# A change to a kernel

A Trainium2 kernel in raw Bass. Each change is traced through the code before it is run; then its result is given, and at the end why.

## The inputs

From the reference program:

~~~python
D_MODEL = 1024
BATCH = 1
SEQ = 256
DEPTH = 2
MIX_WIDTH = D_MODEL
ATT_WIDTH = MIX_WIDTH // 2
FOURIER_WIDTH = MIX_WIDTH - ATT_WIDTH
N_HEADS = 8
HEAD_DIM = ATT_WIDTH // (2 * N_HEADS)
V_HEAD_DIM = 2 * HEAD_DIM
N_FGROUPS = 4
FGROUP_DIM = FOURIER_WIDTH // N_FGROUPS
IN_COLS = 3 * ATT_WIDTH + FOURIER_WIDTH
D_FF = ((8 * D_MODEL + 3 * 256 - 1) // (3 * 256)) * 256
Q_BLOCK = 128
LN_EPS = 1e-5
SUBLN_EPS = 1e-5
ALPHA = (2.0 * DEPTH) ** 0.25
BETA = (8.0 * DEPTH) ** -0.25
LAMBDA_STD = 0.1
DEPTH_2 = 1
N_ATTN_HEADS = 8
HEAD_DIM_2 = 64
ATTN_WIDTH = N_ATTN_HEADS * HEAD_DIM_2
N_CONV_GROUPS = 8
CONV_GROUP_DIM = 64
CONV_WIDTH = N_CONV_GROUPS * CONV_GROUP_DIM
CONV_KSIZE = 3
D_FF_2 = 2816
N_SUBLAYERS = 3
N_MOD = 3
EPS = 1e-6
FFN_RES_WEIGHT = 0.5
MIX_IN_WIDTH = 3 * CONV_WIDTH + 3 * ATTN_WIDTH + 2 * D_MODEL
_drawn_inputs = setup_inputs
def setup_inputs(seed=0):
    out = dict(first_inputs(seed))
    for name, value in second_inputs(seed + 1).items():
        if name != "x":
            out[name + "_2"] = value
    return out
def setup_inputs(seed=0):
    import zlib
    import numpy as np
    out = dict(_drawn_inputs(seed))
    spreads = {}
    factors = {'ln_in_g': 4.515,
     'ln_in_b': 3.253,
     'lam_params': 4.548,
     'subln_g': 8.0,
     'b_f': 8.0,
     'ln1_g': 3.511,
     'ln1_b': 3.409,
     'ln2_g': 3.604,
     'ln2_b': 3.498,
     'norm1_g_2': 8.0,
     'norm2_g_2': 7.262,
     'b_merge_2': 8.0,
     'norm3_g_2': 64.0,
     'final_g_2': 7.961,
     'w_attn_out_2': 3.144}
    for name, (base, spread) in spreads.items():
        noise = np.random.default_rng([zlib.crc32(name.encode()), seed]).standard_normal(out[name].shape)
        drawn = base * np.exp(spread * noise) if base else spread * noise
        out[name] = __import__('jax').numpy.asarray(drawn.astype(out[name].dtype))
    for name, factor in factors.items():
        out[name] = (out[name] * factor).astype(out[name].dtype)
    return out
~~~

## The kernel

This version passes the check below. Parts that the changes do not touch are left out, as marked.

~~~python
import math
from contextlib import ExitStack
import numpy as np
import concourse.bass as bass
from concourse import mybir
F32 = mybir.dt.float32
F32R = mybir.dt.float32r
ALU = mybir.AluOpType
ACT = mybir.ActivationFunctionType
AX_X = mybir.AxisListType.X
P = 128
S = 256
D = 1024
KT = D // P
DEPTH = 2
# ... lines 16 to 18 left out
VD = 64
GROUPS = 4
FF = 2816
FT = FF // (2 * P)
SLOTS = 3
CH = 2048
LAYER_CHUNKS = 8 + 4 + 3 * FT
# ... lines 26 to 29 left out
ADA_STEPS = FT - 3
MODS = 3 * KT
SHIFT_SCALE = 2 * KT
HALF = 512
ALPHA = (2.0 * DEPTH) ** 0.25
LN_EPS = 1e-5
SUBLN_EPS = 1e-5
RMS_EPS = 1e-6
LN1_G, LN1_B, LN2_G, LN2_B, B_F, SUBLN, ONE_MINUS_LI, LAM_INIT, LAM_ROWS = 0, 8, 16, 24, 32, 36, 37, 38, 39
LAYER_COLS = LAM_ROWS + 4 * HD
LNI_G, LNI_B, C_COL, B_ADA, NORM_G, B_MERGE, CONV_W = 0, 8, 16, 24, 96, 120, 136
COMMON_COLS = CONV_W + 12
IDENT, TRI, ONES, MASK, DFT_S, DFT_C, DIST, Q_SCALE = 0, 128, 256, 384, 768, 1024, 1280, 1792
CONST_COLS = Q_SCALE + 4
LN_ROWS, GATE_ROWS, FINAL_ROW = 0, 10, 13
WORK = 10888
COS = S // 2 + 1
HUGE = 3.0e38
V0, V1, Q0, K0, Q1, K1, U0, U1, O0, G0 = 0, 1, 2, 3, 4, 5, 6, 7, 8, 12
def fused_blocks(nc, x, stream, ada, w_f, layer_params, common_params, rows, consts32, out):
    with ExitStack() as ctx:
        def sb(name, shape, dt=F32):
            return ctx.enter_context(nc.sbuf_tensor(name, shape, dt))
        def sem(name):
            return ctx.enter_context(nc.semaphore(name))
# ... lines 55 to 60 left out
        gate_rows = sb("gate_rows", [P, 3, D])
        x_full = sb("x_full", [P, 4, S])
        x_parts = sb("x_parts", [P, KT, 2, S], F32R)
        x_hi, x_lo = x_parts[:, :, 0, :], x_parts[:, :, 1, :]
        mix_hi = sb("mix_hi", [P, KT, S], F32R)
        mix_lo = sb("mix_lo", [P, KT, S], F32R)
# ... lines 67 to 70 left out
        tri_r = sb("tri_r", [P, P], F32R)
        lp = [sb(f"lp{l}", [P, LAYER_COLS]) for l in range(DEPTH)]
        cp = sb("cp", [P, COMMON_COLS])
        c_act = sb("c_act", [P, KT])
        mods = sb("mods", [P, 72])
        gains = sb("gains", [P, 3, KT])
        small = sb("small", [P, 224])
        hid_hi = sb("hid_hi", [P, 2, S], F32R)
        hid_lo = sb("hid_lo", [P, 2, S], F32R)
        hid_hi2 = sb("hid_hi2", [P, 2, S], F32R)
        hid_lo2 = sb("hid_lo2", [P, 2, S], F32R)
        work = sb("work", [P, WORK])
        used = [0]
        def view(n, **dims):
            at = used[0]
# ... lines 86 to 132 left out
        ident = c32[:, IDENT:IDENT + P]
# ... lines 134 to 140 left out
        neg_max = small[:, 0:12].rearrange("p (b c m) -> p b c m", b=3, c=2)
        inv_sums, ratios = small[:, 12:14], small[:, 14:16]
        lam_sum, lam_exp, neg_lam, subg = small[:, 16:18], small[:, 18:20], small[:, 20:21], small[:, 21:22]
        head_eps, head_var, head_rstd = (small[:, a:a + 16].rearrange("p (f a) -> p f a", f=2) for a in (24, 40, 56))
        head_ms = small[:, 72:88].rearrange("p (f a) -> p f a", f=2)
        sums = small[:, 160:192].rearrange("p (h c m) -> p h c m", h=HEADS, c=2)
        bn = small[:, 88:112].rearrange("p (b s) -> p b s", b=4)
        moments = small[:, 112:116].rearrange("p (m a) -> p m a", m=2)
        spread = small[:, 116:118]
# ... lines 150 to 155 stand in the diff
        B = [banks[:, i, :] for i in range(8)]
        GATE, UP = banks[:, 0:2, :], banks[:, 2:4, :]
# ... lines 158 to 163 stand in the diff
        chunk_done = sem("chunk_done")
        consts_landed = sem("consts_landed")
        ident_landed = sem("ident_landed")
        common_landed = sem("common_landed")
# ... lines 168 to 174 left out
        gate_rows_landed = sem("gate_rows_landed")
# ... lines 176 to 185 left out
        mods_step = sem("mods_step")
        proj_evac = sem("proj_evac")
        res_bank = sem("res_bank")
        gated = sem("gated")
        summed = sem("summed")
        bn_done = sem("bn_done")
# ... lines 192 to 197 stand in the diff
        first_z_ready = sem("first_z_ready")
        y_ready = sem("y_ready")
        z_ready = sem("z_ready")
# ... lines 201 to 206 stand in the diff
        h_ready = sem("h_ready")
        gate_rest_kept = sem("gate_rest_kept")
        gate_ready = sem("gate_ready")
# ... lines 210 to 214 left out
        hid_ready = sem("hid_ready")
# ... lines 216 to 275 left out
        def back(n):
            return n if n < 2 * DEPTH else n - 1
        def half_of(n, m):
            return 2 * n + m if n not in (4, 5) else 4 + n + 2 * m
# ... lines 280 to 285 stand in the diff
        MIX_T = (DEPTH * LAYER_CHUNKS + 3 * FT) // SLOTS
        FFN1_T = DEPTH * LAYER_CHUNKS // SLOTS
        assert LAYER_CHUNKS % SLOTS == 0 and (3 * FT) % SLOTS == 0
        LT = LAYER_CHUNKS // SLOTS
        block = ctx.enter_context(nc.Block())
        @block.sync
        def _(sp):
            for b in range(4):
                sp.dma_start(h[:, b // 2, b % 2 * HALF:(b % 2 + 1) * HALF],
                             x[b // 2 * P:(b // 2 + 1) * P, b % 2 * HALF:(b % 2 + 1) * HALF]).then_inc(x_landed[b], 16)
# ... lines 296 to 316 left out
        def _(pool):
# ... lines 318 to 322 left out
            def load_gain_rows(n):
                for a in range(2):
                    pool.dma_start(gain_rows[:, a, :], rows[LN_ROWS + 2 * n + a:LN_ROWS + 2 * n + a + 1, :]
                                   .broadcast_to([P, D])).then_inc(gain_rows_landed, 16)
            def residual_stream(n, chunks):
                pool.wait_ge(gain_rows_landed, 32 * n + 32)
                pool.wait_ge(x_ready, 8 * n + 8)
                pool.wait_ge(lo_ready, chunks)
                pool.wait_ge(z_ready, Z_MADE[n + 1])
                pool.wait_ge(first_z_ready, 2 * n + 2)
                for b in range(4):
                    cols = slice(b % 2 * HALF, (b % 2 + 1) * HALF)
                    nc.gpsimd.tensor_tensor(h[:, b // 2, cols], z[:, b // 2, cols], gain_rows[:, 0, cols], ALU.mult)\
                        .then_inc(h_scaled, 1)
                for b in range(4):
                    cols = slice(b % 2 * HALF, (b % 2 + 1) * HALF)
                    pool.wait_ge(h_scaled, 4 * n + b + 1)
                    nc.gpsimd.tensor_tensor(h[:, b // 2, cols], h[:, b // 2, cols], gain_rows[:, 1, cols], ALU.add)\
                        .then_inc(h_ready, 1)
                pool.wait_ge(h_ready, 4 * n + 4)
# ... lines 343 to 347 left out
            def ada_tiles(f):
                first = ADA_STEPS * f
                pool.dma_start(ada_raw, ada[first]).then_inc(ada_landed, 16)
# ... lines 351 to 355 left out
            nc.gpsimd.memset(ones_r[:, :].bitcast(F32), 1.0).then_inc(ones_ready, 1)
# ... lines 357 to 370 stand in the diff
                residual_stream(2 * l + 1, 3 * LT * l + G0 + 3)
                load_gain_rows(2 * l + 2)
# ... lines 373 to 385 left out
        def _(pe):
            def passes(out, wh, wl, xh, xl, natural, start, stop):
                if natural:
                    pairs = ((xh, wh), (xh, wl), (xl, wh))
                else:
                    pairs = ((wh, xh), (wh, xl), (wl, xh))
                for i, (stationary, moving) in enumerate(pairs):
                    last = nc.tensor.matmul(out, stationary, moving, start=start and i == 0,
                                            stop=stop and i == 2, skip_group_check=True)
                return last
            def projection(t, j, bank, xh, xl, ks=range(KT), order=tuple(range(KT)), natural=False, before=None):
# ... lines 397 to 399 left out
                for i in ks:
# ... lines 401 to 403 left out
                    for n in range(2):
                        cols = slice(n * P, (n + 1) * P)
# ... lines 406 to 408 left out
                        else:
                            last = passes(bank[:, n * S:(n + 1) * S], wh[:, k, cols], wl[:, k, cols], xh[:, k, :],
                                          xl[:, k, :], False, i == 0 and n == 0, i == KT - 1)
# ... lines 412 to 419 stand in the diff
                pe.wait_ge(x_ready, 8 * back(n) + k + 1)
            def split_projection(t, j, pair):
                pe.wait_ge(lo_ready, 3 * t + (j + 1))
                wh, wl = chunk(w_hi, j % SLOTS, KT), chunk(w_lo, j % SLOTS, KT)
                for k in range(KT):
                    for n in range(2):
                        cols = slice(n * P, (n + 1) * P)
                        nc.tensor.matmul(pair[:, n, :], wh[:, k, cols], x_parts[:, k, :, :].rearrange("p a n -> p (a n)"),
                                         start=k == 0, stop=False, skip_group_check=True)
                        last = nc.tensor.matmul(pair[:, n, 0:S], wl[:, k, cols], x_hi[:, k, :], start=False,
# ... lines 430 to 435 stand in the diff
                    high_row(n_in, k)
                    for part in (wh, wl):
# ... lines 438 to 444 left out
                last.then_inc(chunk_done, 1)
# ... lines 446 to 459 left out
            def token_projection(t, j, banks, c, n):
# ... lines 461 to 483 left out
                for i in range(4):
# ... lines 485 to 487 left out
                    for m in range(2):
                        last = nc.tensor.matmul(banks[m][:, :], x_hi[:, k, m * P:(m + 1) * P], wl[:, i, :],
# ... lines 490 to 496 stand in the diff
                for i in rows:
# ... lines 498 to 516 stand in the diff
                    if m == 0:
# ... lines 518 to 522 left out
                    for k in range(4 * c, 4 * c + 4):
                        if m == 1 and k in (0, 2, 4):
                            pe.wait_ge(z_ready, made + k // 2 + 1)
                        last = nc.tensor.transpose(XT[k // 2][:, k % 2 * S + m * P:k % 2 * S + (m + 1) * P],
# ... lines 527 to 539 stand in the diff
                    split_projection(t, j, GATE)
                    pe.wait_ge(up_ready, FT * f + i)
# ... lines 542 to 545 left out
                ffn_down(t, j + 4, FT * f, first=True)
                with pe.Fori(0, FT - 3) as i:
# ... lines 548 to 556 stand in the diff
                    at = SHIFT_SCALE * P + c * HALF
                    nc.tensor.matmul(pair[c][:, :], ones, ada_acc[:, at:at + HALF], start=True, stop=True)\
                        .then_inc(gates_reduced, 1)
            def sum_shifts(f):
                pe.wait_ge(ada_step, KT * ADA_STEPS * (f + 1))
                pe.wait_ge(gate_ready, FT * f + FT)
# ... lines 563 to 573 left out
            for l in range(DEPTH):
# ... lines 575 to 596 left out
                def values(h):
                    pe.wait_ge(aT_ready, 8 * l + (h + 1))
                    bank = B[2 + h // 4]
                    for m in range(2):
                        at = m * S + h % 4 * VD
                        for kk in range(2):
                            last = nc.tensor.matmul(bank[:, at:at + VD], aT_s[:, h % 2, kk, m * P:(m + 1) * P],
                                                    v_s[:, kk, h * VD:(h + 1) * VD], start=kk == 0, stop=kk == 1,
                                                    skip_group_check=True)
                    last.then_inc(o_done, 1)
                def fourier_tables(l, pair):
                    pe.wait_ge(consts_landed, 16)
                    pe.wait_ge(wf_landed, 16 * DEPTH)
                    for c, part in ((0, cos_c), (1, neg_sin_c)):
                        nc.tensor.matmul(pair[c][:, :], part, wf[l][:, :, :].rearrange("p g n -> p (g n)"),
                                         start=True, stop=True).then_inc(tables_done, 1)
                def first_token(g):
                    last = nc.tensor.matmul(B[2][:, g:g + 1], tables[:, 0, g * P:(g + 1) * P], u_s[:, g, 0:1],
# ... lines 615 to 617 left out
                def fourier_features(f):
                    pe.wait_ge(folded_ready, 4 * l + 2 * f + 2)
                    for g in (2 * f, 2 * f + 1):
                        for c in range(2):
                            at = (2 * (g % 2) + c) * P
# ... lines 623 to 644 left out
                def mixed_tile(k):
                    if k >= 4:
                        pe.wait_ge(mix_f_ready, 4 * l + (k - 3))
                    else:
# ... lines 649 to 655 stand in the diff
                for c in range(2):
# ... lines 657 to 711 left out
                mixed_row(1, 2)
# ... lines 713 to 719 stand in the diff
                    fourier_tables(1, B[0:2])
                transposes(2 * l + 1)
                if l > 0:
                    pe.wait_ge(gate_sums_kept, 2 * l)
                else:
                    pe.wait_ge(tables_kept, 4)
                ffn(t, G0, l, 2 * l + 1, True)
            sum_gates(1, B[6:8], lambda c: pe.wait_ge(summed, 4 * 3 + c + 3))
# ... lines 728 to 800 left out
            def out_projection(j, banks, xh, xl, first_tile, ready):
                pe.wait_ge(lo_ready, 3 * t + (j + 1))
                wh, wl = chunk(w_hi, (j) % SLOTS, 4), chunk(w_lo, (j) % SLOTS, 4)
                for k in range(4):
                    ready(k)
                    for n in range(4):
                        cols = slice(n * P, (n + 1) * P)
# ... lines 808 to 810 left out
                last.then_inc(chunk_done, 1)
            for j, banks in ((20, B[2:4]), (21, B[4:6])):
                out_projection(j, banks, mix_hi, mix_lo, 4, lambda k: pe.wait_ge(conv_ready, k + 1))
            for j, banks in ((22, B[6:8]), (23, B[0:2])):
                if j == 23:
                    pe.wait_ge(proj_evac, EV + 18)
                out_projection(j, banks, mix_hi, mix_lo, 0, lambda k: pe.wait_ge(o2_ready, k + 1))
# ... lines 818 to 826 stand in the diff
        @block.scalar
        def _(act):
            def split(t, j, first=False):
                act.wait_ge(raw_landed[j % SLOTS], landed(t, j))
                if not first:
                    act.wait_ge(chunk_done, 3 * t + (j - 2))
                nc.scalar.activation(w_hi[j % SLOTS][:, :], raw[j % SLOTS][:, :], ACT.Copy).then_inc(hi_ready, 1)
# ... lines 834 to 845 stand in the diff
                    act.wait_ge(offset_ready, n + 1)
                else:
                    act.wait_ge(inv_root_ready, half_of(n, 0) + 1)
                for b in range(2):
                    cols = slice(b * HALF, (b + 1) * HALF)
                    if n < 4:
                        if n > 0:
                            act.wait_ge(summed, 4 * (n - 1) + b + 1)
                        nc.scalar.activation(z[:, 0, cols], h[:, 0, cols], ACT.Identity, bias=offset,
                                             scale=inv_root[:, 0:1]).then_inc(first_z_ready, 1)
                    else:
                        act.wait_ge(squares_done, b + 1)
                        nc.scalar.activation(z[:, 0, cols], h[:, 0, cols], ACT.Copy, scale=inv_root[:, 0:1])\
                            .then_inc(first_z_ready, 1)
# ... lines 860 to 865 stand in the diff
                        act.wait_ge(summed, 4 * (n - 2) + b + 1)
                    nc.scalar.activation(z[:, b // 2, cols], h[:, b // 2, cols], ACT.Square, scale=D ** -0.5,
                                         accum_out=squares[:, b:b + 1]).then_inc(squares_done, 1)
            def ffn(t, j, f, final=False):
                def gate_rest_out(t, j):
                    act.wait_ge(chunk_done, 3 * t + (j + 1))
                    nc.scalar.activation(gate_rest.rearrange("p (a n) -> p a n", a=2), GATE[:, :, S:2 * S], ACT.Copy)\
                        .then_inc(gate_rest_kept, 1)
                def silu(n):
                    act.wait_ge(gate_ready, n + 1)
# ... lines 876 to 1195 left out
        def _(dve):
# ... lines 1197 to 1207 left out
            def tile_of(buffer, b):
                return buffer[:, b // 2, b % 2 * HALF:(b % 2 + 1) * HALF]
            def piece_of(buffer, b, start, stop):
                return buffer[:, b // 2, b % 2 * HALF + start:b % 2 * HALF + stop]
            def bank_summed(n, b, chunks):
                if b == 3:
                    dve.wait_ge(chunk_done, chunks)
                else:
                    dve.wait_ge(res_bank, 3 * (n - 1 if n < 5 else n - 2) + b + 1)
            def layer_stats(n, b):
                m = b // 2
                nc.vector.bn_stats(bn[:, b, :], tile_of(h, b)).then_inc(bn_done, 1)
                if b % 2 == 1:
                    dve.wait_ge(bn_done, 4 * n + b + 1)
                    nc.vector.bn_aggr(moments[:, m, :], bn[:, 2 * m:2 * m + 2, :].rearrange("p a s -> p (a s)"))\
                        .then_inc(moments_ready, 1)
                    dve.wait_ge(moments_ready, 2 * n + m + 1)
                    nc.vector.tensor_scalar(spread[:, m:m + 1], moments[:, m, 1:2], LN_EPS, None, ALU.add)\
                        .then_inc(spread_ready, 1)
            def layer_residual(n, chunks, banks=range(4)):
                dve.wait_ge(h_ready, 4 * n)
                for b in banks:
                    bank_summed(n, b, chunks)
                    nc.vector.scalar_tensor_tensor(tile_of(h, b), tile_of(h, b), ALPHA, RES[b][:, :], ALU.mult,
                                                   ALU.add).then_inc(summed, 1)
                    dve.wait_ge(summed, 4 * (n - 1) + b + 1)
                    layer_stats(n, b)
                    if b == 2 and n < 2 * DEPTH:
                        first_offset(n)
            def first_offset(n):
                dve.wait_ge(inv_root_ready, 2 * n + 1)
                nc.vector.scalar_tensor_tensor(offset, moments[:, 0, 0:1], -1.0, inv_root[:, 0:1], ALU.mult, ALU.mult)\
                    .then_inc(offset_ready, 1)
            def layer_scaled(n):
                dve.wait_ge(inv_root_ready, 2 * n + 2)
# ... lines 1243 to 1288 stand in the diff
                                        cp[:, B_ADA + MODS * f:B_ADA + MODS * f + SHIFT_SCALE], ALU.add)\
                    .then_inc(ada_kept, 1)
                dve.wait_ge(ada_kept, f + 1)
                nc.vector.scalar_tensor_tensor(gains[:, f, :], mods[:, MODS * f + KT:MODS * f + 2 * KT], 1.0,
                                               cp[:, NORM_G + KT * f:NORM_G + KT * f + KT], ALU.add, ALU.mult)\
                    .then_inc(mods_step, 1)
            def keep_gates(f):
                dve.wait_ge(gate_rows_landed, 48)
# ... lines 1297 to 1370 left out
            for l in range(DEPTH):
# ... lines 1372 to 1378 stand in the diff
                    dve.wait_ge(hi_ready, 1)
                    nc.vector.tensor_tensor(w_lo[0][:, CH // 2:], raw[0][:, CH // 2:],
                                            w_hi[0][:, CH // 2:].bitcast(F32), ALU.subtract).then_inc(lo_ready, 1)
                    input_split(0, range(KT // 2, KT))
# ... lines 1383 to 1389 stand in the diff
                split(t, 3)
                dve.wait_ge(common_landed, 16)
# ... lines 1392 to 1521 left out
                mix_fourier(3)
# ... lines 1523 to 1529 stand in the diff
                if l + 1 < DEPTH:
                    layer_residual(2 * l + 2, LAYER_CHUNKS * (l + 1))
            def last_rows(m):
                for b in (2 * m, 2 * m + 1):
                    nc.vector.scalar_tensor_tensor(tile_of(z, b), tile_of(h, b), moments[:, m, 0:1],
                                                   gain_rows[:, 0, b % 2 * HALF:(b % 2 + 1) * HALF], ALU.subtract,
                                                   ALU.mult).then_inc(y_ready, 1)
                dve.wait_ge(inv_root_ready, half_of(4, m) + 1)
                for b in (2 * m, 2 * m + 1):
                    dve.wait_ge(y_ready, b + 1)
                    nc.vector.scalar_tensor_tensor(tile_of(h, b), tile_of(z, b), inv_root[:, m:m + 1],
                                                   gain_rows[:, 1, b % 2 * HALF:(b % 2 + 1) * HALF], ALU.mult,
                                                   ALU.add).then_inc(h_ready, 1)
# ... lines 1543 to 1546 left out
            layer_residual(4, LAYER_CHUNKS * DEPTH, (2,))
            sum_of_squares(5, 0)
# ... lines 1549 to 1561 stand in the diff
            split(t, 2)
# ... lines 1563 to 1648 left out
            for j, banks in ((22, B[6:8]), (23, B[0:2])):
# ... lines 1650 to 1655 left out
                for q in range(2):
# ... lines 1657 to 1659 left out
                    nc.vector.tensor_tensor(branch[:, 2 * p:2 * p + 2, :], branch[:, 2 * p:2 * p + 2, :],
                                            sig_b[:, 2 * p:2 * p + 2, :], ALU.add).then_inc(merged_done, 1)
# ... lines 1662 to 1669 left out
            split(t, 27)
# ... lines 1671 to 1677 stand in the diff
            gated_residual(8, N_CHUNKS)
            dve.wait_ge(final_row_landed, 16)
            def out_tile(b):
                m = b // 2
                dve.wait_ge(inv_root_ready, 2 * 8 + m + 1)
                nc.vector.scalar_tensor_tensor(tile_of(z, b), tile_of(h, b), inv_root[:, m:m + 1],
                                               gain_rows[:, 0, b % 2 * HALF:(b % 2 + 1) * HALF], ALU.mult,
                                               ALU.mult).then_inc(out_ready, 1)
# ... lines 1686 to 1729 left out
    chunks = []
# ... lines 1731 to 1750 left out
        rows = a["lam_params"][l]
        for at, v in ((LN1_G, a["ln1_g"][l]), (LN1_B, a["ln1_b"][l]), (LN2_G, a["ln2_g"][l]),
                      (LN2_B, a["ln2_b"][l]), (B_F, a["b_f"][l])):
# ... lines 1754 to 1761 left out
    rows = [a["ln_in_g"], a["ln_in_b"]]
# ... lines 1763 to 1782 left out
~~~

## The check

Each version is built for the chip and then run in the instruction-level simulator with its race detector on. The run must end, and the outputs must be finite and agree with the reference within bounds. A version can fail by a data race, a semaphore race, a deadlock, NaN or inf, wrong values, a read of memory that it has not written, or a refusal by the build. The simulator fills memory that was never written with NaN and refuses most reads of bytes that still belong to an earlier tile. The race detector takes semaphore waits and drains, with what follows from them, as order. Queue order serves between TensorE's matmuls and transposes, except in the row-tile case below; on another engine it does not order a compute instruction's write after an earlier compute instruction's read, whatever the distance. It also counts as data races, when nothing orders them, two engines on one PSUM bank and 32-partition quadrant, reads included; two matmuls from different row tiles of one tiling mode into one bank and quadrant; and two Pool instructions in which different Q7 cores both read or both write the same 16 partitions, the cores being counted from each operand's start partition. A wait on an engine's compute instruction covers its earlier compute instructions. Most reads of SBUF or PSUM bytes last written under another tensor's name are refused, padding included.

## Change 1, to the kernel above

~~~diff
--- before.py
+++ after.py
@@ -150,6 +150,7 @@
         inv_root = small[:, 118:120]
         neg_half = small[:, 192:200]
         squares = small[:, 124:128]
+        left_square, partial = small[:, 129:130], small[:, 130:131]
         y_bias = small[:, 132:136]
         offset = small[:, 128:129]
         banks = ctx.enter_context(nc.psum_tensor("bank", [P, 8, 512], F32))
@@ -158,6 +159,8 @@
         RES = B[4:8]
         SCORES = B[4:8]
         XT = B[2:6]
+        def copy_bank(n):
+            return B[0] if n == 5 else B[6]
         raw_landed = [sem(f"raw_landed{i}") for i in range(SLOTS)]
         hi_ready = sem("hi_ready")
         lo_ready = sem("lo_ready")
@@ -192,6 +195,12 @@
         moments_ready = sem("moments_ready")
         squares_done = sem("squares_done")
         spread_ready = sem("spread_ready")
+        left_done = sem("left_done")
+        left_gated = sem("left_gated")
+        left_added = sem("left_added")
+        left_summed = sem("left_summed")
+        left_squared = sem("left_squared")
+        partial_ready = sem("partial_ready")
         neg_half_ready = sem("neg_half_ready")
         inv_root_ready = sem("inv_root_ready")
         offset_ready = sem("offset_ready")
@@ -201,6 +210,9 @@
         transposed = sem("transposed")
         x_full_ready = sem("x_full_ready")
         x_hi_ready = sem("x_hi_ready")
+        first_hi_ready = sem("first_hi_ready")
+        first_copied = sem("first_copied")
+        first_full_ready = sem("first_full_ready")
         last_hi_ready = sem("last_hi_ready")
         x_ready = sem("x_ready")
         h_scaled = sem("h_scaled")
@@ -280,6 +292,7 @@
         FIRST_Z = {0: 0, 1: 1, 2: 2, 3: 3, 5: 4}
         Z_MADE = {0: 0, 1: 3, 2: 6, 3: 9, 4: 12, 5: 12, 6: 15, 7: 20}
         LAST_Z = ((2, 0, S), (2, S, HALF), (3, 0, HALF))
+        HALVED = (7, 8)
         CASTS = KT - 2
         def landed(t, j):
             return 16 * (t + (j // SLOTS + 1))
@@ -357,14 +370,15 @@
             pool.wait_ge(neg_half_ready, 1)
             inverse_root(0)
             pool.wait_ge(raw_landed[1], 16)
+            load_gain_rows(0)
             for l in range(DEPTH):
                 pool.dma_start(lp[l][:, :], layer_params[l]).then_inc(params_landed, 16)
-            load_gain_rows(0)
-            for i in range(3):
-                pool.dma_start(gate_rows[:, i, :], rows[GATE_ROWS + i:GATE_ROWS + i + 1, :].broadcast_to([P, D]))\
-                    .then_inc(gate_rows_landed, 16)
             for l in range(DEPTH):
-                residual_stream(2 * l, 3 * LT * l + 4)
+                residual_stream(2 * l, 3 * LT * l + (4 if l > 0 else 3))
+                if l == 0:
+                    for i in range(3):
+                        pool.dma_start(gate_rows[:, i, :], rows[GATE_ROWS + i:GATE_ROWS + i + 1, :]
+                                       .broadcast_to([P, D])).then_inc(gate_rows_landed, 16)
                 load_gain_rows(2 * l + 1)
                 head_roots(l)
                 inverse_root(2 * l + 1)
@@ -412,8 +426,10 @@
                 if ks[-1] == KT - 1:
                     last.then_inc(chunk_done, 1)
             def high_row(n, k):
-                if k < CASTS:
-                    pe.wait_ge(x_hi_ready, CASTS * back(n) + k + 1)
+                if k == 0:
+                    pe.wait_ge(first_hi_ready, back(n) + 1)
+                elif k < CASTS:
+                    pe.wait_ge(x_hi_ready, (CASTS - 1) * back(n) + k)
                 else:
                     pe.wait_ge(last_hi_ready, (KT - CASTS) * back(n) + k - CASTS + 1)
             def low_row(n, k):
@@ -430,6 +446,8 @@
                                                 stop=k == KT - 1, skip_group_check=True)
                 last.then_inc(chunk_done, 1)
             def entry_projection(t, j, pair, n_in):
+                if n_in == 5:
+                    pe.wait_ge(first_full_ready, back(5) + 1)
                 pe.wait_ge(lo_ready, 3 * t + (j + 1))
                 wh, wl = chunk(w_hi, j % SLOTS, KT), chunk(w_lo, j % SLOTS, KT)
                 for k in range(KT):
@@ -490,7 +508,7 @@
                                                 start=False, stop=k == KT - 1, skip_group_check=True)
                 last.then_inc(chunk_done, 1)
             def to_residual(t, j, source, first, before=lambda k: None, rows=range(2), banks=range(4), stop=False,
-                            say=False):
+                            part=slice(0, HALF), out=None, done=None):
                 xh, xl, tiles = source
                 pe.wait_ge(lo_ready, 3 * t + (j + 1))
                 wh, wl = chunk(w_hi, j % SLOTS, 2), chunk(w_lo, j % SLOTS, 2)
@@ -498,19 +516,28 @@
                     k = tiles[i]
                     before(k)
                     for b in banks:
-                        cols = slice(b % 2 * HALF, (b % 2 + 1) * HALF)
+                        cols = slice(b % 2 * HALF + part.start, b % 2 * HALF + part.stop)
                         tokens = slice(b // 2 * P, (b // 2 + 1) * P)
-                        last = passes(RES[b][:, :], wh[:, i, cols], wl[:, i, cols], xh[:, k, tokens],
-                                      xl[:, k, tokens], True, first and i == 0, stop and i == 1)
-                if rows[-1] == 1 and banks[-1] == 3 or say:
-                    last.then_inc(chunk_done if banks[-1] == 3 else res_bank, 1)
-            def last_to_residual(t, j, sources, before=lambda k: None, between=lambda: None):
+                        last = passes(RES[b][:, part] if out is None else out, wh[:, i, cols], wl[:, i, cols],
+                                      xh[:, k, tokens], xl[:, k, tokens], True, first and i == 0, stop and i == 1)
+                if done is not None:
+                    last.then_inc(done, 1)
+            def last_to_residual(n, t, j, sources, before=lambda k: None, between=lambda: None, spare=None):
                 to_residual(t, j, sources[0], False, before, banks=range(3))
                 between()
                 for b in range(3):
-                    to_residual(t, j + 1, sources[1], False, before, banks=(b,), stop=True, say=True)
-                to_residual(t, j, sources[0], False, banks=(3,))
-                to_residual(t, j + 1, sources[1], False, banks=(3,), stop=True)
+                    to_residual(t, j + 1, sources[1], False, before, banks=(b,), stop=True, done=res_bank)
+                if spare is None:
+                    to_residual(t, j, sources[0], False, banks=(3,), done=chunk_done)
+                    to_residual(t, j + 1, sources[1], False, banks=(3,), stop=True, done=chunk_done)
+                    return
+                left, right = slice(0, S), slice(S, HALF)
+                to_residual(t, j, sources[0], True, banks=(3,), part=left, out=spare[:, left])
+                to_residual(t, j + 1, sources[1], False, banks=(3,), stop=True, part=left, out=spare[:, left],
+                            done=left_done)
+                pe.wait_ge(left_added, HALVED.index(n) + 1)
+                to_residual(t, j, sources[0], False, banks=(3,), part=right, done=chunk_done)
+                to_residual(t, j + 1, sources[1], False, banks=(3,), stop=True, part=right, done=chunk_done)
             def transposes(n):
                 for b in range(4) if n in FIRST_Z else (0, 2, 1, 3):
                     m, c = b // 2, b % 2
@@ -527,13 +554,21 @@
                                                    z[:, m, k * P:(k + 1) * P], ident)
                         if m == 1 and k % 2 == 1:
                             last.then_inc(transposed, 1)
+                        if k == 1:
+                            last = nc.tensor.transpose(copy_bank(n)[:, m * P:(m + 1) * P], z[:, m, 0:P], ident)
+                            if m == 1:
+                                last.then_inc(first_copied, 1)
             def ffn_down(t, j, step, first=False):
                 pe.wait_ge(hid_ready, step + 1)
-                to_residual(t, j, (hid_hi, hid_lo, (0, 1)), first)
-            def last_downs(t, j, step):
+                to_residual(t, j, (hid_hi, hid_lo, (0, 1)), first, done=chunk_done)
+            def last_downs(n, t, j, step):
+                def between():
+                    pe.wait_ge(hid_ready, step + 2)
+                    if n in HALVED:
+                        pe.wait_ge(gate_ready, step + 2)
                 pe.wait_ge(hid_ready, step + 1)
-                last_to_residual(t, j, ((hid_hi, hid_lo, (0, 1)), (hid_hi2, hid_lo2, (0, 1))),
-                                 between=lambda: pe.wait_ge(hid_ready, step + 2))
+                last_to_residual(n, t, j, ((hid_hi, hid_lo, (0, 1)), (hid_hi2, hid_lo2, (0, 1))), between=between,
+                                 spare=B[0] if n in HALVED else None)
             def ffn(t, j, f, n_in, with_ada):
                 def gate_up(t, j, i):
                     pe.wait_ge(gate_ready, FT * f + i)
@@ -548,9 +583,12 @@
                     gate_up(t + i, j + 5, i + 2)
                     ffn_down(t + i, j + 7, FT * f + i + 1)
                 gate_up(t + (FT - 3), j + 5, FT - 1)
-                last_downs(t + (FT - 3), j + 7, FT * f + (FT - 2))
+                last_downs((2, 4, 6, 8)[f], t + (FT - 3), j + 7, FT * f + (FT - 2))
                 if with_ada:
                     sum_shifts(f)
+            def left_read(n, c):
+                if c == 1:
+                    pe.wait_ge(left_summed, HALVED.index(n) + 1)
             def sum_gates(f, pair, free=lambda c: None):
                 for c in range(2):
                     free(c)
@@ -649,7 +687,8 @@
                         pe.wait_ge(mix_a_ready, 2 * l + (k // 2 + 1))
                 def mixed_row(i, tile, banks=range(4)):
                     to_residual(t, O0 + i, (mix_hi, mix_lo, (tile - tile % 2, tile - tile % 2 + 1)), i == 0,
-                                mixed_tile, rows=(tile % 2,), banks=banks)
+                                mixed_tile, rows=(tile % 2,), banks=banks,
+                                done=chunk_done if tile % 2 == 1 else None)
                 transposes(2 * l)
                 if l > 0:
                     pe.wait_ge(ada_kept, l)
@@ -713,7 +752,8 @@
                 fourier_tokens(0)
                 fourier_tokens(1)
                 mixed_row(1, 3)
-                last_to_residual(t, O0 + 2, ((mix_hi, mix_lo, (4, 5)), (mix_hi, mix_lo, (6, 7))), mixed_tile)
+                last_to_residual(2 * l + 1, t, O0 + 2, ((mix_hi, mix_lo, (4, 5)), (mix_hi, mix_lo, (6, 7))),
+                                 mixed_tile)
                 if l > 0:
                     sum_gates(l - 1, B[0:2])
                 else:
@@ -818,9 +858,9 @@
             def merged(k):
                 pe.wait_ge(merged_ready, k // 2 + 1)
             for i in range(2):
-                to_residual(t, 24 + i, (x_hi, x_lo, (2 * i, 2 * i + 1)), i == 0, merged)
-            last_to_residual(t, 26, ((x_hi, x_lo, (4, 5)), (x_hi, x_lo, (6, 7))), merged)
-            sum_gates(2, B[0:2])
+                to_residual(t, 24 + i, (x_hi, x_lo, (2 * i, 2 * i + 1)), i == 0, merged, done=chunk_done)
+            last_to_residual(7, t, 26, ((x_hi, x_lo, (4, 5)), (x_hi, x_lo, (6, 7))), merged, spare=B[1])
+            sum_gates(2, B[0:2], lambda c: left_read(7, c))
             transposes(7)
             pe.wait_ge(gate_sums_kept, 6)
             ffn(MIX_T, MIX_CHUNKS, 3, 7, False)
@@ -834,12 +874,17 @@
             def input_full(n, gain, shift, ks=range(KT)):
                 for k in ks:
                     act.wait_ge(transposed, 4 * back(n) + k // 2 + 1)
+                    source = XT[k // 2][:, k % 2 * S:(k % 2 + 1) * S]
+                    if k == 0:
+                        nc.scalar.activation(x_hi[:, 0, :], source, ACT.Identity, bias=shift(0), scale=gain(0))\
+                            .then_inc(first_hi_ready, 1)
+                        continue
                     if k >= 4:
                         act.wait_ge(x_ready, 8 * back(n) + k - 3)
-                    nc.scalar.activation(x_full[:, k % 4, :], XT[k // 2][:, k % 2 * S:(k % 2 + 1) * S], ACT.Identity,
-                                         bias=shift(k), scale=gain(k)).then_inc(x_full_ready, 1)
+                    nc.scalar.activation(x_full[:, k % 4, :], source, ACT.Identity, bias=shift(k), scale=gain(k))\
+                        .then_inc(x_full_ready, 1)
                     if k >= CASTS:
-                        act.wait_ge(x_full_ready, 8 * back(n) + k + 1)
+                        act.wait_ge(x_full_ready, 7 * back(n) + k)
                         nc.scalar.activation(x_hi[:, k, :], x_full[:, k % 4, :], ACT.Copy).then_inc(last_hi_ready, 1)
             def first_scaled(n):
                 if n < 4:
@@ -860,6 +905,11 @@
             def sums_of_squares(n, banks=range(4)):
                 for b in banks:
                     cols = slice(b % 2 * HALF, (b % 2 + 1) * HALF)
+                    if b == 3 and n in HALVED:
+                        act.wait_ge(left_summed, HALVED.index(n) + 1)
+                        nc.scalar.activation(z[:, 1, HALF:HALF + S], h[:, 1, HALF:HALF + S], ACT.Square,
+                                             scale=D ** -0.5, accum_out=left_square).then_inc(left_squared, 1)
+                        cols = slice(HALF + S, D)
                     if n == 5:
                         act.wait_ge(h_ready, 4 * 4 + b + 1)
                     else:
@@ -1243,46 +1293,91 @@
                 for b, start, stop in LAST_Z:
                     nc.vector.tensor_scalar(piece_of(z, b, start, stop), piece_of(h, b, start, stop), moments[:, 1, 0:1],
                                             inv_root[:, 1:2], ALU.subtract, ALU.mult).then_inc(z_ready, 1)
+            LEFT, RIGHT = slice(HALF, HALF + S), slice(HALF + S, D)
             def gated_residual(n, chunks):
                 i = n - 6
+                factor = 1.0 if i == 1 else 0.5
+                halves = n in HALVED
+                at = HALVED.index(n) if halves else 0
+                def gated_left(source, step, done):
+                    nc.vector.scalar_tensor_tensor(z[:, 1, LEFT], source, factor, gate_rows[:, i, LEFT], ALU.mult,
+                                                   ALU.mult).then_inc(left_gated, 1)
+                    dve.wait_ge(left_gated, 2 * at + step)
+                    nc.vector.tensor_tensor(h[:, 1, LEFT], h[:, 1, LEFT], z[:, 1, LEFT], ALU.add).then_inc(done, 1)
+                if halves:
+                    dve.wait_ge(chunk_done, chunks - 2)
+                    gated_left(RES[3][:, 0:S], 1, left_added)
                 for b in range(4):
+                    cols = slice(b % 2 * HALF, (b % 2 + 1) * HALF)
+                    if b == 3 and halves:
+                        dve.wait_ge(left_done, at + 1)
+                        dve.wait_ge(left_added, at + 1)
+                        gated_left(B[1 if n == 7 else 0][:, 0:S], 2, left_summed)
+                        if n < 8:
+                            rms_scaled(n, 0, (0,))
+                        cols = RIGHT
                     bank_summed(n, b, chunks)
-                    nc.vector.scalar_tensor_tensor(tile_of(z, b), RES[b][:, :], 1.0 if i == 1 else 0.5,
-                                                   gate_rows[:, i, b % 2 * HALF:(b % 2 + 1) * HALF], ALU.mult,
-                                                   ALU.mult).then_inc(gated, 1)
+                    nc.vector.scalar_tensor_tensor(z[:, b // 2, cols], RES[b][:, HALF - (cols.stop - cols.start):HALF],
+                                                   factor, gate_rows[:, i, cols], ALU.mult, ALU.mult).then_inc(gated, 1)
                     dve.wait_ge(gated, 4 * i + b + 1)
-                    nc.vector.tensor_tensor(tile_of(h, b), tile_of(h, b), tile_of(z, b), ALU.add).then_inc(summed, 1)
+                    nc.vector.tensor_tensor(h[:, b // 2, cols], h[:, b // 2, cols], z[:, b // 2, cols], ALU.add)\
+                        .then_inc(summed, 1)
                     if b == 2:
                         sum_of_squares(n, 0)
             def sum_of_squares(n, m):
+                if m == 1 and n in HALVED:
+                    at = HALVED.index(n)
+                    dve.wait_ge(left_squared, at + 1)
+                    dve.wait_ge(squares_done, 4 * (n - 5) + 3)
+                    nc.vector.scalar_tensor_tensor(partial, squares[:, 2:3], RMS_EPS, left_square, ALU.add, ALU.add)\
+                        .then_inc(partial_ready, 1)
+                    dve.wait_ge(partial_ready, at + 1)
+                    dve.wait_ge(squares_done, 4 * (n - 5) + 4)
+                    nc.vector.tensor_scalar(spread[:, 1:2], partial, squares[:, 3:4], None, ALU.add)\
+                        .then_inc(spread_ready, 1)
+                    return
                 dve.wait_ge(squares_done, 4 * (n - 5) + 2 * m + 2)
                 nc.vector.tensor_scalar(spread[:, m:m + 1], squares[:, 2 * m:2 * m + 1], squares[:, 2 * m + 1:2 * m + 2],
                                         RMS_EPS, ALU.add, ALU.add).then_inc(spread_ready, 1)
-            def rms_scaled(n, m):
+            def rms_scaled(n, m, banks=range(4)):
                 dve.wait_ge(inv_root_ready, half_of(n, m) + 1)
                 for b, start, stop in LAST_Z if m == 1 else ((0, 0, HALF), (1, 0, HALF)):
+                    if b not in banks:
+                        continue
                     nc.vector.tensor_scalar(piece_of(z, b, start, stop), piece_of(h, b, start, stop),
                                             inv_root[:, m:m + 1], None, ALU.mult).then_inc(z_ready, 1)
             def rms_norm(n, t, j):
                 if n == 5:
                     split_part(t, j, 0, 1)
                 else:
-                    rms_scaled(n, 0)
+                    rms_scaled(n, 0, (1,) if n in HALVED else (0, 1))
                 sum_of_squares(n, 1)
                 rms_scaled(n, 1)
                 if n < 7:
                     keep_shifts(n - 4)
-            def input_split(n, ks=range(KT)):
+            def first_row(n, gain, shift):
+                dve.wait_ge(first_copied, back(n) + 1)
+                if n > 0:
+                    dve.wait_ge(x_ready, 8 * back(n))
+                nc.vector.tensor_scalar(x_full[:, 0, :], copy_bank(n)[:, 0:S], gain, shift, ALU.mult, ALU.add)\
+                    .then_inc(first_full_ready, 1)
+                dve.wait_ge(first_full_ready, back(n) + 1)
+                dve.wait_ge(first_hi_ready, back(n) + 1)
+                nc.vector.tensor_tensor(x_lo[:, 0, :], x_full[:, 0, :], x_hi[:, 0, :].bitcast(F32), ALU.subtract)\
+                    .then_inc(x_ready, 1)
+            def input_split(n, ks):
                 for k in ks:
-                    at = 8 * back(n) + k + 1
-                    dve.wait_ge(x_full_ready, at)
+                    dve.wait_ge(x_full_ready, 7 * back(n) + k)
                     if k < CASTS:
                         nc.vector.tensor_copy(x_hi[:, k, :], x_full[:, k % 4, :]).then_inc(x_hi_ready, 1)
-                        dve.wait_ge(x_hi_ready, CASTS * back(n) + k + 1)
+                        dve.wait_ge(x_hi_ready, (CASTS - 1) * back(n) + k)
                     else:
                         dve.wait_ge(last_hi_ready, (KT - CASTS) * back(n) + k - CASTS + 1)
                     nc.vector.tensor_tensor(x_lo[:, k, :], x_full[:, k % 4, :], x_hi[:, k, :].bitcast(F32),
                                             ALU.subtract).then_inc(x_ready, 1)
+            def modulation_column(i):
+                dve.wait_ge(mods_step, i + 1)
+                return gains[:, i, 0:1], mods[:, MODS * i:MODS * i + 1]
             def keep_shifts(f):
                 dve.wait_ge(shifts_reduced, f + 1)
                 nc.vector.tensor_tensor(mods[:, MODS * f:MODS * f + SHIFT_SCALE], B[1][:, 0:SHIFT_SCALE],
@@ -1372,7 +1467,9 @@
                 t = LT * l
                 layer_scaled(2 * l)
                 if l == 0:
-                    input_split(0, range(0, KT // 2))
+                    dve.wait_ge(common_landed, 16)
+                    first_row(0, cp[:, LNI_G:LNI_G + 1], cp[:, LNI_B:LNI_B + 1])
+                    input_split(0, range(1, KT // 2))
                     dve.wait_ge(first_half_hi, 2)
                     nc.vector.tensor_tensor(w_lo[0][:, 0:CH // 2], raw[0][:, 0:CH // 2],
                                             w_hi[0][:, 0:CH // 2].bitcast(F32), ALU.subtract).then_inc(first_half_lo, 1)
@@ -1383,7 +1480,8 @@
                     split(t, 1)
                 else:
                     keep_shifts(l - 1)
-                    input_split(2 * l, range(0, KT // 2))
+                    first_row(2 * l, lp[l - 1][:, LN2_G:LN2_G + 1], lp[l - 1][:, LN2_B:LN2_B + 1])
+                    input_split(2 * l, range(1, KT // 2))
                     split(t, 1)
                     input_split(2 * l, range(KT // 2, KT))
                 split(t, 2)
@@ -1523,7 +1621,8 @@
                 split(t, 12)
                 layer_residual(2 * l + 1, LAYER_CHUNKS * l + O0 + 4)
                 layer_scaled(2 * l + 1)
-                input_split(2 * l + 1)
+                first_row(2 * l + 1, lp[l][:, LN1_G:LN1_G + 1], lp[l][:, LN1_B:LN1_B + 1])
+                input_split(2 * l + 1, range(1, KT))
                 split(t, 13)
                 split(t, 14)
                 ffn(t, G0, l, True)
@@ -1549,13 +1648,15 @@
             layer_residual(4, LAYER_CHUNKS * DEPTH, (3,))
             last_rows(1)
             rms_norm(5, FFN1_T, 1)
-            input_split(5)
+            first_row(5, *modulation_column(0))
+            input_split(5, range(1, KT))
             split_part(FFN1_T, 1, 1, 4)
             split(FFN1_T, 2)
             ffn(FFN1_T, 0, 2, True)
             gated_residual(6, 3 * MIX_T)
             rms_norm(6, MIX_T, 1)
-            input_split(6, range(0, KT // 2))
+            first_row(6, *modulation_column(1))
+            input_split(6, range(1, KT // 2))
             split(MIX_T, 1)
             input_split(6, range(KT // 2, KT))
             t = MIX_T
@@ -1671,7 +1772,8 @@
             split(t, 28)
             gated_residual(7, 3 * MIX_T + MIX_CHUNKS)
             rms_norm(7, t, 29)
-            input_split(7)
+            first_row(7, *modulation_column(2))
+            input_split(7, range(1, KT))
             split(t, 29)
             split(t, 30)
             ffn(MIX_T, MIX_CHUNKS, 3, False, final=True)
~~~

### Trace

1. Hunks in order.
- `small`: columns 129 and 130 become `left_square` and `partial`.
- `copy_bank`: B[0] for n=5, else B[6].
- Nine semaphores and `HALVED=(7,8)` are added.
- Pool: `load_gain_rows(0)` moves ahead of the `lp` loads, the `gate_rows` DMAs move behind `residual_stream(0)`, and its chunk wait for l=0 drops from 4 to 3.
- PE: `high_row` is recounted; `entry_projection` waits at n=5; `to_residual` takes `part`, `out`, `done`; `last_to_residual` gets a spare bank; `transposes` adds a second copy of tile 0; `last_downs`, `left_read`, `mixed_row` and the callers follow.
- ACT: row 0 goes straight into `x_hi`; the squares of bank 3 are split.
- DVE: `gated_residual` is halved, `sum_of_squares` has a partial, `rms_scaled` takes banks, and `first_row` and `modulation_column` are new.

2. Row counts. ACT increments `x_full_ready` for k=1..7, seven per input, and waits `7 * back(n) + k`. At n=0, k=6 the value is 6. At n=5 (back 4), k=1 it is 29, the first of that input. At n=7 (back 6), k=7 it is 49, the total. `x_hi_ready` rises for k=1..5, and both DVE and `high_row` wait `5*back+k`. `last_hi_ready` stays at two per input. `x_ready` still gets one from `first_row` and seven from `input_split`, so Pool's `8 * n + 8` holds.

3. Does `x_full[:,0]` race, now that DVE writes row 0 and ACT row 4? ACT at k=4 waits `x_ready` at 8*back+1, which only the row-0 subtraction supplies. In the other direction, `first_row` for n>0 waits `x_ready` 8*back(n), so the earlier reads of slot 0 are over. `x_lo` waits both `first_full_ready` and `first_hi_ready`. ACT's `x_hi[:,0]` write follows `transposed`, behind PE's reads of the former input. DVE's double rounding may differ from ACT's fused one in the last bit, but `x_lo` is taken from `x_full`, so the pair still sums to a valid value.

4. Operands of `first_row`: an fp32 PSUM source, two fp32 [P,1] scalars and SBUF output are legal on VectorE. `cp` is guarded by `common_landed`. `modulation_column(0..2)` waits 1, 2, 3; `keep_shifts(0)` runs at l=1, `keep_shifts(1)` in `rms_norm(5)` and `keep_shifts(2)` in `rms_norm(6)`, all earlier in DVE order. The DVE wait that covers `lp` stands in omitted lines.

5. Copy bank on entry. Is B[6] still being read when PE writes it? For n=1,2,3 PE waits `first_z_ready`; ACT there waits `offset_ready`, and `first_offset` runs after bank 2 has been summed. For n=6 and 7 the first `z_ready` comes from `rms_scaled`, after the bank-2 read and its `gated` wait. For n=5, B[6:8] serves `sum_gates(1)`, hence B[0]; its last gate readers are upstream of that input's z.

6. Copy bank on exit. For n=5, `entry_projection` would write GATE, which holds B[0], but `pe.wait_ge(first_full_ready, back(5) + 1)` asks for 5, which inputs 0,1,2,3,5 give. For n=1,3,7 the next write to B[6] is `ffn_down`, behind full projections that need every `x_ready`. For n=0,2,6 the projections' bank choice is in omitted lines. The wait on `ada_kept` after `transposes(2 * l)` guards B[1], which suggests B[0:2] is first there; nothing printed puts B[6] before row 0 is ready.

7. Inside `transposes`, the copy at k=1 reads `z[:, m, 0:P]`, already awaited for k=0. It happens only with c=0, once per m, and the inc sits on m=1. The `transposed` increment is attached before `last` is reassigned.

8. Spare bank, n=7. PE writes B[1][:, 0:256] with `first` True on chunk 26, so the first pass starts and the rest add, then chunk 27 adds and increments `left_done`. B[1]'s earlier content, from j=23, is consumed before the last merged tiles that `merged` awaits. Afterwards `sum_gates(2)` writes B[1] only after `left_summed` 1, and B[0] is not the spare. The Trainium skill says the start clears bits for the whole bank; no live group shares it.

9. Spare bank, n=8. B[0] held gate 10. The step is FT*3+9, and `between` waits `gate_ready` 44, which is every gate. ACT's `gate_rest` read also belongs to that chain, since hid 44 is awaited. No collision is found.

10. RES[3]. DVE waits `chunk_done` chunks−2, so all older writes to bank 7 are complete. PE then touches banks 4, 5, 6 and the spare, and waits `left_added` 1 or 2 before bank 7's right half. That half keeps accumulating with start False. The left sum is RES[3] left plus spare, each times factor and gate row, added separately; this is linear, so the value agrees. Hardware allows reading a partial sum under synchronisation, per the skill's PSUM page.

11. Deadlock? DVE does `split(t, 28)` before the left step; ACT's split 28 needs only chunk 25. ACT's split 29 needs chunk 26, which needs `left_added`, DVE's first act in the residual. In the loop, `sum_of_squares(n, 0)` needs only the squares of banks 0 and 1. `rms_scaled(n, 0, (0,))` needs Pool's root of that. PE does not need z until its residual is finished. No cycle.

12. DVE's own hazards. `left_gated` reaches 1,2 then 3,4 and the waits are 2*at+step. `left_added` is awaited before z LEFT is rewritten and h LEFT is reread. ACT's square over z LEFT waits `left_summed`. `rms_scaled` of tile 0 overwrites z behind `squares_done` through the root. `partial` combines squares 2, eps and left; then square 3 is added, with waits 3 and 4 of each group. For n=8 the reuse of both columns is behind n=7's root.

13. `gated` and `summed` still step four per n. The slice `HALF - (cols.stop - cols.start):HALF` is 256:512 for RIGHT and 0:512 otherwise. `z_ready` yields 1+1+3 at n=7, as before.

14. `done` rewrite. The old rule incremented for row 1 with bank 3 last; now each caller passes it. FFN, merge and last calls match. `mixed_row` drops the bank test: an odd tile issued with banks ending before 3 would now count twice. Printed calls `mixed_row(1, 2)` and `mixed_row(1, 3)` use all banks; others are in omitted lines, so this remains open. `res_bank` remains three per residual.

15. Pool order. `keep_gates` waits 48, still supplied once h_ready 4 has passed. `gain_rows` for n=1 reloads after `h_ready`. The earlier lo wait only lets h start sooner, with z guarded by `z_ready` and `first_z_ready`.

16. Weighing. No certain fault appears in the printed lines. The riskiest new access is DVE's read of bank 7 left while PE is still in the residual; it is closed by `pe.wait_ge(left_added, HALVED.index(n) + 1)` together with the `chunks - 2` wait. The remaining doubts are `mixed_row` bank splits and the first projection banks, both unseen. The forecast is a pass.

Verdict before the run: it passes the check (chance of passing: 77 in 100).

### Result

The version passed the check.

## Why change 1 passed

A near version failed with a data race:

~~~text
PsumBankConflict: PSUM bank conflict (core 0): Activation READ(bank) and the earlier DVE READ(bank) both use PSUM bank 2, partitions 0-31, and nothing orders them: the earlier instruction is DVE instruction #13 and engine Activation is only synchronized with DVE instructions through #10.
[cut]
~~~

From that version to this one (the hunks that bear on the fault; 9 others are left out):

~~~diff
--- before.py
+++ after.py
@@ -160,4 +160,6 @@
         SCORES = B[4:8]
         XT = B[2:6]
+        def copy_bank(n):
+            return B[0] if n == 5 else B[6]
         raw_landed = [sem(f"raw_landed{i}") for i in range(SLOTS)]
         hi_ready = sem("hi_ready")
@@ -210,4 +212,5 @@
         x_hi_ready = sem("x_hi_ready")
         first_hi_ready = sem("first_hi_ready")
+        first_copied = sem("first_copied")
         first_full_ready = sem("first_full_ready")
         last_hi_ready = sem("last_hi_ready")
@@ -444,4 +447,6 @@
                 last.then_inc(chunk_done, 1)
             def entry_projection(t, j, pair, n_in):
+                if n_in == 5:
+                    pe.wait_ge(first_full_ready, back(5) + 1)
                 pe.wait_ge(lo_ready, 3 * t + (j + 1))
                 wh, wl = chunk(w_hi, j % SLOTS, KT), chunk(w_lo, j % SLOTS, KT)
@@ -550,4 +555,8 @@
                         if m == 1 and k % 2 == 1:
                             last.then_inc(transposed, 1)
+                        if k == 1:
+                            last = nc.tensor.transpose(copy_bank(n)[:, m * P:(m + 1) * P], z[:, m, 0:P], ident)
+                            if m == 1:
+                                last.then_inc(first_copied, 1)
             def ffn_down(t, j, step, first=False):
                 pe.wait_ge(hid_ready, step + 1)
@@ -1376,8 +1357,8 @@
                     keep_shifts(n - 4)
             def first_row(n, gain, shift):
-                dve.wait_ge(transposed, 4 * back(n) + 1)
+                dve.wait_ge(first_copied, back(n) + 1)
                 if n > 0:
                     dve.wait_ge(x_ready, 8 * back(n))
-                nc.vector.tensor_scalar(x_full[:, 0, :], XT[0][:, 0:S], gain, shift, ALU.mult, ALU.add)\
+                nc.vector.tensor_scalar(x_full[:, 0, :], copy_bank(n)[:, 0:S], gain, shift, ALU.mult, ALU.add)\
                     .then_inc(first_full_ready, 1)
                 dve.wait_ge(first_full_ready, back(n) + 1)
~~~

The easiest break is row 0, which two engines now read from PSUM. ACT in `input_full` reads `XT[k // 2]` for k=0 and k=1, both in bank 2, after waiting on `transposed` only. DVE's `first_row` makes its own fp32 copy at the same time. What keeps them apart is `copy_bank(n)[:, 0:S]`: bank 6, or bank 0 for n=5, filled by the extra `nc.tensor.transpose` and announced by `first_copied`. ACT's input reads use banks 2 to 5 only.

In the near version `first_row` waited on `transposed` and read `XT[0][:, 0:S]`, so no wait ordered DVE and ACT within bank 2. The message names an Activation read and DVE instruction #13, a read, on bank 2, with ACT synchronized only through #10. #13 is likely the `tensor_scalar` in `first_row` for n=0; the ACT read is likely k=0 or k=1. The rule comes from the message and from the skill's PSUM page: two engines on one bank and 32-partition quadrant collide, reads against reads included.

The borrowed bank is released by `pe.wait_ge(first_full_ready, back(5) + 1)` for n=5, and before `ffn_down` by projections that need every `x_ready`. For n=0, 2 and 6 the next writer is in left-out lines.

On a chip. No chip run of this version is shown, and a pass in the simulator leaves that open.

The trace in hindsight. The forecast was right. The trace missed the main hazard, though: steps 3, 5 and 6 check x_full, entry to the copy bank and exit from it, but none asks whether ACT and DVE read one bank together, which is why `copy_bank` exists. Step 16 ranks bank 7 first; its handshake is sound. Recounted: 7*4+1=29 and 7*7=49 for `x_full_ready`, 5 for `first_full_ready`, 33+9+2=44 for the last hid and gate waits, nine semaphores. Steps 4 (`lp`), 5 (B[0] at n=5), 6 (n=0, 2, 6), 8 (readers of B[1] after j=23) and 14 (other `mixed_row` calls) lean on left-out lines; for the simulator, the pass settles those doubts.

To carry over. When a change makes a second engine read a PSUM result, list every engine's reads of that bank and quadrant between the same waits. Two engines' reads of one bank and quadrant need an order or a separate bank or quadrant, and a separate bank needs a wait that covers its fill and a wait before its next writer.
